# A change to a kernel

A Trainium2 kernel in raw Bass. Each change is traced through the code before it is run; then its result is given, and at the end why.

## The inputs

From the reference program:

~~~python
D_MODEL = 1024
BATCH = 1
SEQ = 2048
DEPTH = 1
HEAD_DIM = 64
MIX_WIDTH = D_MODEL
FOX_HEADS = (MIX_WIDTH // 2) // HEAD_DIM
SWA_Q_HEADS = (MIX_WIDTH // 2) // HEAD_DIM
SWA_KV_HEADS = 2
SWA_GROUP = SWA_Q_HEADS // SWA_KV_HEADS
WINDOW = 128
Q_BLOCK = 128
ROPE_THETA = 10000.0
RMS_EPS = 1e-6
FOX_W = FOX_HEADS * HEAD_DIM
SWA_W = SWA_Q_HEADS * HEAD_DIM
SWA_KV_W = SWA_KV_HEADS * HEAD_DIM
IN_SIZES = (FOX_W, FOX_W, FOX_W, FOX_HEADS, FOX_W, SWA_W, SWA_KV_W, SWA_KV_W, SWA_W)
IN_WIDTH = FOX_W * 4 + FOX_HEADS + SWA_W * 2 + SWA_KV_W * 2
N_META = 16
MIX_WIDTH_2 = D_MODEL
ATTN_WIDTH = MIX_WIDTH_2 // 2
HGRN_WIDTH = MIX_WIDTH_2 - ATTN_WIDTH
ATTN_HEADS = 8
ATTN_HEAD_DIM = ATTN_WIDTH // ATTN_HEADS
KV_RANK = 128
IDX_HEADS = 4
IDX_DIM = 64
TOPK_MAX = 256
HGRN_EXPAND = 128
HGRN_HEADS = HGRN_WIDTH // HGRN_EXPAND
HGRN_CHUNK = 64
REL_BUCKETS = 32
REL_MAX_DIST = 128
DN_ALPHA = (2 * DEPTH) ** 0.25
DN_BETA = (8 * DEPTH) ** -0.25
EPS = 1e-6
def setup_inputs(seed=0):
    out = dict(first_inputs(seed))
    for name, value in second_inputs(seed + 1).items():
        if name != "x":
            out[name + "_2"] = value
    return out
def setup_inputs(seed=0):
    import zlib
    import numpy as np
    out = dict(_drawn_inputs(seed))
    spreads = {}
    factors = {'sinks': 8.0,
     'meta_tokens_2': 6.66,
     'rel_bias_2': 8.0,
     'kv_norm_g_2': 8.0,
     'hgrn_norm_g_2': 2.851,
     'ln_b_2': 2.676}
    for name, (base, spread) in spreads.items():
        noise = np.random.default_rng([zlib.crc32(name.encode()), seed]).standard_normal(out[name].shape)
        drawn = base * np.exp(spread * noise) if base else spread * noise
        out[name] = __import__('jax').numpy.asarray(drawn.astype(out[name].dtype))
    for name, factor in factors.items():
        out[name] = (out[name] * factor).astype(out[name].dtype)
    return out
~~~

## The kernel

This version passes the check below. Parts that the changes do not touch are left out, as marked.

~~~python
import numpy as np
from contextlib import ExitStack
import concourse.bass as bass
from concourse import mybir
F32 = mybir.dt.float32
F32R = mybir.dt.float32r
BF16 = mybir.dt.bfloat16
I32 = mybir.dt.int32
ALU = mybir.AluOpType
ACT = mybir.ActivationFunctionType
AX = mybir.AxisListType
ds = bass.ds
P = 128
S = 2048
D = 1024
NT = S // P
DC = D // P
NMETA = 16
E = NMETA + S
# ... lines 20 to 22 left out
        self.eng, self.sem, self.at, self.lap, self.base = eng, sem, 0, 0, 0
    def up(self, ins):
        ins.then_inc(self.sem, 1)
        self.at += 1
        return ins
    def settle(self):
        self.eng.wait_ge(self.sem, self.lap + self.at)
    def enter(self, i, per):
        self.base, self.per, self.lap = self.at, per, i * per
    def leave(self, laps):
        assert self.at - self.base == self.per, (self.at - self.base, self.per)
        self.lap = 0
        self.at = self.base + self.per * laps
class Memory:
    def __init__(self, nc, own, used):
        self.nc, self.own, self.used = nc, own, used
    def sb(self, name, shape, dt=F32):
        return self.own.enter_context(self.nc.sbuf_tensor(name, shape, dt))
    def ps(self, name, shape, dt=F32):
        return self.own.enter_context(self.nc.psum_tensor(name, shape, dt))
    def sem(self, name):
        self.used.append(self.nc.alloc_semaphore(name=name))
        return self.used[-1]
# ... lines 46 to 51 left out
def stage_modulate(nc, used, x, c, w_ada, b_ada, g_pre, g_post, hT, gate_row, positions, inv_freq, turns):
    hT_hi, hT_lo = hT
    HALF = 12
# ... lines 55 to 66 left out
        ident = m.sb("identA", [P, P])
        ones = m.sb("onesA", [P, P])
# ... lines 69 to 75 left out
        pos, ang, turn, red = (m.sb(n, [P, 512]) for n in ("pos", "ang", "turn", "red"))
# ... lines 77 to 83 left out
        s_x = [m.sem(f"a_x_loaded{i}") for i in range(4)]
        s_const = m.sem("a_constants_made")
        s_sig = m.sem("a_sigmoid_of_c")
# ... lines 87 to 92 left out
        s_std = m.sem("a_root")
# ... lines 94 to 99 left out
        s_dve = m.sem("a_dve_own")
        s_gp = m.sem("a_pool_own")
# ... lines 102 to 282 left out
        self.products = self.full
RING = 4
# ... lines 285 to 287 left out
        self.before = before
    def tile(self):
        return self.i * self.pt + self.t0
# ... lines 291 to 298 left out
def stage_project(nc, used, tag, hT, w, jobs, forget=None):
# ... lines 300 to 309 left out
        if any(j.pieces is not None for j in jobs):
# ... lines 311 to 333 left out
        s_tick = m.sem(tag + "tick")
# ... lines 335 to 376 left out
            def load(job, n, pl):
                sp.wait_ge(s_split, pl.tile())
                if job.pieces is None:
                    sp.dma_start(w_raw[:, :, 0:job.width], wv[:, :, ds(n * job.width + job.first, job.width)]
                                 ).then_inc(s_raw, 16)
                else:
                    (a0, a1), *rest = job.pieces[n]
                    sp.dma_start(w_raw[:, :, 0:a1 - a0], wv[:, :, a0:a1]).then_inc(s_raw, 16)
                    if rest:
                        (b0, b1), = rest
                        sp.dma_start(w_raw[:, :, a1 - a0:a1 - a0 + b1 - b0], wv[:, :, b0:b1]).then_inc(s_rest, 16)
# ... lines 388 to 550 left out
H = 8
def make_masks(gp, own_, ident, mask_diag=None, mask_prev=None):
    own_.up(gp.memset(ident, 0.0))
    own_.settle()
    own_.up(gp.affine_select(out=ident, in_=ident, compare_op=ALU.not_equal, fill=1.0, base=0,
                             pattern=[[-1, P]], channel_multiplier=1))
# ... lines 557 to 569 left out
def stage_out(nc, used, tag, gated_T, part, gates, w_out, rows_in, rows_out, gate_row=None, ln=None):
# ... lines 571 to 573 left out
    with ExitStack() as own:
# ... lines 575 to 596 left out
        s_x = [m.sem(n_(f"rows_loaded{i}")) for i in range(2)]
        s_sig = m.sem(n_("sigmoid"))
# ... lines 599 to 602 left out
        s_ssq, s_var, s_std = m.sem(n_("ssq")), m.sem(n_("var")), m.sem(n_("root"))
        s_res = [m.sem(n_(f"result{i}")) for i in range(2)]
        s_st = [m.sem(n_(f"stored{i}")) for i in range(2)]
        s_dve = m.sem(n_("dve_own"))
# ... lines 607 to 750 left out
def stage_turn(nc, used, rows, meta, blocks, hT_meta, HT):
    NB = 4
    with ExitStack() as own:
        m = Memory(nc, own, used)
        ident = m.sb("identT", [P, P])
# ... lines 756 to 758 left out
        s_x = [m.sem(f"t_rows_loaded{j}") for j in range(NB)]
# ... lines 760 to 762 left out
        s_m, s_const, s_gp = m.sem("t_meta_loaded"), m.sem("t_identity"), m.sem("t_pool_own")
        s_st = m.sem("t_blocks_stored")
        s_mt, s_mh, s_ml = m.sem("t_meta_turned"), m.sem("t_meta_high"), m.sem("t_meta_low")
        block = own.enter_context(nc.Block())
        @block.sync
        def _(sp):
            sp.dma_start(mt[:], meta[:, :]).then_inc(s_m, 16)
            with sp.Fori(0, NT // NB) as i:
                for j in range(NB):
                    sp.wait_ge(s_tr[j], i)
                    sp.dma_start(xt[:, j, :], rows[ds(i * (NB * P) + j * P, P), :]).then_inc(s_x[j], 16)
        @block.gpsimd
        def _(gp):
            own_ = Tally(gp, s_gp)
            own_.up(gp.memset(ident[:], 0.0))
            own_.settle()
            gp.affine_select(out=ident[:], in_=ident[:], compare_op=ALU.not_equal, fill=1.0, base=0,
                             pattern=[[-1, P]], channel_multiplier=1).then_inc(s_const, 1)
            for b in range(2, NT // NB):
                for j in range(NB):
                    gp.wait_ge(s_lo[j], b + 1)
                for part in range(2):
                    gp.dma_start(HT[part, b - 2], blocks[part][b][:].bitcast(F32)).then_inc(s_st, 16)
            gp.wait_ge(s_st, 64)
        @block.tensor
        def _(pe):
            pe.wait_ge(s_const, 1)
            pe.wait_ge(s_m, 16)
            for k in range(DC):
                last = pe.transpose(pT[:, NB - 1, k * NMETA:(k + 1) * NMETA], mt[:, k * P:(k + 1) * P],
                                    ident[0:NMETA, 0:NMETA])
            last.then_inc(s_mt, 1)
            pe.wait_ge(s_ml, 1)
            with pe.Fori(0, NT // NB) as i:
                for j in range(NB):
                    pe.wait_ge(s_x[j], i * 16 + 16)
                    pe.wait_ge(s_lo[j], i)
                    for k in range(DC):
                        last = pe.transpose(pT[:, j, k * P:(k + 1) * P], xt[:, j, k * P:(k + 1) * P], ident[:])
                    last.then_inc(s_tr[j], 1)
        @block.scalar
        def _(act):
            act.wait_ge(s_mt, 1)
            act.activation(hT_meta[0][:], pT[:, NB - 1, 0:DC * NMETA].rearrange("p (k r) -> p k r", k=DC),
                           ACT.Copy).then_inc(s_mh, 1)
            for i in range(NT // NB):
                for j in range(NB):
                    act.wait_ge(s_tr[j], i + 1)
                    act.activation(blocks[0][i][:, :, j * P:(j + 1) * P],
                                   pT[:, j, :].rearrange("p (k r) -> p k r", k=DC), ACT.Copy).then_inc(s_hi, 1)
        @block.vector
        def _(v):
            v.wait_ge(s_mh, 1)
            v.tensor_tensor(hT_meta[1][:], pT[:, NB - 1, 0:DC * NMETA].rearrange("p (k r) -> p k r", k=DC),
                            hT_meta[0][:].bitcast(F32), ALU.subtract).then_inc(s_ml, 1)
            for i in range(NT // NB):
                for j in range(NB):
                    at = slice(j * P, (j + 1) * P)
                    v.wait_ge(s_hi, i * NB + j + 1)
                    v.tensor_tensor(blocks[1][i][:, :, at], pT[:, j, :].rearrange("p (k r) -> p k r", k=DC),
                                    blocks[0][i][:, :, at].bitcast(F32), ALU.subtract).then_inc(s_lo[j], 1)
# ... lines 824 to 993 stand in the diff
            v.wait_ge(s_c, 32)
            v.tensor_tensor(lp[:], lraw[:], lraw[:], ALU.subtract).then_inc(s_lb0, 1)
            v.wait_ge(s_lb1, 1)
            own_.up(v.reciprocal(linv[:], lexp[:]))
            own_.settle()
            own_.up(v.tensor_tensor(lp[:], lexp[:], linv[:], ALU.mult))
            own_.settle()
            own_.up(v.tensor_tensor(lb[:], lp[:], lp[:], ALU.subtract))
# ... lines 1002 to 1125 stand in the diff
RANK = 128
BUCKETS = 32
NE = NT + 1
BAND = P + 96 + NMETA
BACK = BAND - P - NMETA
PITCH = 368
def bucket_table():
    exact = BUCKETS // 2
    dist = np.maximum(P + BACK + NMETA - 1 - np.arange(PITCH), 0)
    large = exact + (np.log(np.maximum(dist, 1).astype(np.float32) / np.float32(exact)) / np.float32(np.log(128 / exact))
# ... lines 1136 to 1147 left out
def stage_lift(nc, used, CK, CKm, kv_norm_g, w_uk, w_uv, rel_bias, tables, KTs, VE, BVs, QT, QTs):
    with ExitStack() as own:
        m = Memory(nc, own, used)
        ident = m.sb("identL", [P, P])
        c, sq = m.sb("cL", [P, E]), m.sb("sqL", [P, E])
        scale = m.sb("scaleL", [P, 2, 512])
        g, eps = m.sb("gL", [P, 1]), m.sb("epsL", [P, 1])
# ... lines 1155 to 1157 left out
        cT = m.sb("cTL", [P, E])
        rb, ones, rbB = m.sb("rbL", [BUCKETS, H]), m.sb("onesL", [BUCKETS, P]), m.sb("rbBL", [BUCKETS, H, P])
# ... lines 1160 to 1168 left out
        s_in, s_const, s_gp, s_dve = (m.sem("l_" + n) for n in ("loaded", "constants", "pool_own", "dve_own"))
        s_bv, s_sq, s_ss, s_ln, s_std, s_cn = (m.sem("l_" + n) for n in (
            "bias_columns", "squares", "squares_summed", "log_mean_square", "inverse_root", "normalised"))
        s_tr, s_tc = m.sem("l_uk_turned"), m.sem("l_uk_copied")
        s_k, s_v, s_b = m.sem("l_keys"), m.sem("l_values"), m.sem("l_bias")
# ... lines 1174 to 1176 left out
        s_qh, s_ql = m.sem("l_queries_high"), m.sem("l_queries_low")
        s_kst, s_vst, s_bst = ([m.sem(f"l_{n}_stored{b}") for b in range(2)] for n in ("keys", "values", "bias"))
# ... lines 1179 to 1184 left out
        def _(sp):
# ... lines 1186 to 1215 left out
            for t in range(NE):
                rows, at = latent(t)
# ... lines 1218 to 1233 left out
        def _(v):
# ... lines 1235 to 1259 left out
            for t in range(NE):
                rows = latent(t)[0]
# ... lines 1262 to 1290 left out
        def _(pe):
# ... lines 1292 to 1315 left out
            for t in range(NE):
                rows, at = latent(t)
# ... lines 1318 to 1323 left out
NJ = S // QB4
# ... lines 1325 to 1329 left out
class Sweep:
# ... lines 1331 to 1361 left out
    def columns(self, h, j, kt):
        if self.heads[h].local:
            return max(0, kt - 4 * j) * P, min(QB4, (kt - 4 * j + 2) * P)
        return max(0, kt * P - self.meta - j * QB4), QB4
    def keys(self, j, kt):
# ... lines 1367 to 1378 left out
def stage_attend(nc, used, tag, heads, NB, rel=None, turns=None, sinks=None):
# ... lines 1380 to 1383 left out
    PVLAG, TAIL, SR, PR, MR = 2, 10, 3, 3, 6
    HALF = QB4 // 2
# ... lines 1386 to 1390 left out
    with ExitStack() as own:
        m = Memory(nc, own, used)
        n_ = lambda s: tag + s
        ident = m.sb(n_("ident"), [P, P])
# ... lines 1395 to 1413 left out
            bias = m.sb(n_("bias"), [P, 2, 3, BAND], F32R)
# ... lines 1415 to 1419 left out
            only = m.sb(n_("only"), [P, P])
        pM = m.ps(n_("pM"), [P, 2, QB4])
# ... lines 1422 to 1424 left out
        s_const = m.sem(n_("constants_made"))
        s_gp, s_dve = m.sem(n_("pool_own")), m.sem(n_("dve_own"))
# ... lines 1427 to 1430 left out
        s_v = [m.sem(n_(f"values_loaded{b}")) for b in range(NB)]
        s_z = [m.sem(n_(f"gates_loaded{b}")) for b in range(2)]
# ... lines 1433 to 1437 left out
        s_st = [m.sem(n_(f"output_stored{b}")) for b in range(2)]
# ... lines 1439 to 1489 left out
            def load_values(h):
                b = h % NB
                if h >= NB:
                    sp.wait_ge(s_pv, sw.head_unit0[h - NB + 1])
                if meta:
                    sp.dma_start(vv[0:NMETA, b, NT, 0:HD], heads[h].v[NT * P:E]).then_inc(s_v[b], 16)
                sp.dma_start(vv[:, b, 0:NT, 0:HD], heads[h].v[0:NT * P].rearrange("(t p) d -> p t d", p=P)
                             ).then_inc(s_v[b], 16)
# ... lines 1498 to 1879 left out
def stage_choose(nc, used, blocks, hT_meta, HT, w, strips, QI, KW, MK, MKT):
    CH = 512
    FREE = TOPK // P
    NQ = NT - FREE
# ... lines 1884 to 1886 left out
    RING, PER = 4, 6
# ... lines 1888 to 1890 left out
    products = [(n, q) for n, (z, s) in enumerate(tiles)
                for q in ([2 * z, 2 * z + 1] + ([4] if z == 0 and s.meta is not None else []))]
# ... lines 1893 to 1906 left out
    def group(i, kt):
        return range(kt, min(kt + 4, i + 2))
# ... lines 1909 to 1918 left out
        ident, causal = m.sb("identI", [P, P]), m.sb("causalI", [P, P])
# ... lines 1920 to 1923 left out
        key, bit, cand, low, mask = (m.sb(n + "I", [P, NQ], I32) for n in ("key", "bit", "cand", "low", "msk"))
        ones = m.sb("onesbI", [P, NQ], I32)
        T, bias, count, want, quota = (m.sb(n + "I", [P, NQ]) for n in ("T", "bias", "count", "want", "quota"))
# ... lines 1927 to 1934 left out
        eq, rank, one_row = shared[:, 0:2048], shared[:, 2048:4096], shared[:, 4096:5120].bitcast(BF16)
        turned = shared[:, 5120:6144].bitcast(BF16).rearrange("p (s a k) -> p s a k", s=4, a=4)
# ... lines 1937 to 1943 left out
        s_in, s_const, s_gp, s_dve, s_act = (m.sem("i_" + n) for n in (
            "weights_loaded", "constants", "pool_own", "dve_own", "act_own"))
# ... lines 1946 to 1950 left out
        s_mk, s_st = m.sem("i_mask"), m.sem("i_mask_stored")
        s_mt, s_mc = m.sem("i_mask_turned"), m.sem("i_mask_copied")
# ... lines 1953 to 2284 left out
def build_program(nc, x, c, positions, w_ada, b_ada, g_pre, w_in, b_fgate, sinks, w_out, g_post, meta_tokens,
# ... lines 2286 to 2289 left out
    def scratch(name, shape, dt=F32):
        return nc.dram_tensor("scratch_" + name, shape, dt, kind="Internal").ap()
    HALF = SCRATCH_ROW
    X1 = scratch("x1", (S, D))
    used = []
# ... lines 2295 to 2330 left out
    QH = scratch("qh", (HALF, S))
    FH, FHm = scratch("fh", (HALF, S)), scratch("fh_meta", (HALF, NMETA))
    IV, IVm = scratch("ih", (HALF, S)), scratch("ih_meta", (HALF, NMETA))
# ... lines 2334 to 2355 left out
        stage_choose(nc, used, [[pair[part] for pair in kept] for part in range(2)], hT_meta, HT, w_in_2, strips,
                     QI, KW, MK, MKT)
# ... lines 2358 to 2388 left out
~~~

## The check

Each version is built for the chip and then run in the instruction-level simulator with its race detector on. The run must end, and the outputs must be finite and agree with the reference within bounds. A version can fail by a data race, a semaphore race, a deadlock, NaN or inf, wrong values, a read of memory that it has not written, or a refusal by the build. The simulator fills memory that was never written with NaN and refuses most reads of bytes that still belong to an earlier tile.

## Change 1, to the kernel above

~~~diff
--- before.py
+++ after.py
@@ -824,170 +824,227 @@
 GH, GD = 4, 128
 LEVELS = [64, 32, 16, 8, 4, 2, 1]
 def stage_recur(nc, used, QH, FH, FHm, IV, IVm, lb_raw, norm_g, RR):
-    NI = 2 + len(LEVELS)
     NL = len(LEVELS)
     NG = NT // 4
+    seq = []
+    for a in range(0, GH, 2):
+        b, last = a + 1, a + 2 == GH
+        if a == 0:
+            seq += [("prepare", a), ("keys", a), ("queries", a), ("prepare", b), ("keys", b), ("queries", b),
+                    (0, a), (0, b), ("values", a), ("values", b)]
+        for l in range(1, NL + 1):
+            for h in (a, b):
+                seq.append((l, h))
+                if l == 1 and a:
+                    seq.append(("norm", h - 2))
+            if l == 4 and not last:
+                seq += [("prepare", a + 2), ("prepare", b + 2)]
+        seq += [("turn", a), ("turn", b), ("update", a), ("update", b)]
+        if last:
+            seq += [("out", a), ("out", b), ("norm", a), ("norm", b)]
+        else:
+            seq += [("keys", a + 2), ("keys", b + 2), ("out", a), ("queries", a + 2), (0, a + 2), ("out", b),
+                    ("queries", b + 2), (0, b + 2), ("values", a + 2), ("values", b + 2)]
+    order = {}
+    grid = product = 0
+    levels = {}
+    for step, h in seq:
+        if step in range(NL + 1) or step == "norm":
+            order[step, h] = grid
+            grid += 1
+        elif step in ("values", "turn", "update", "out"):
+            order[step, h] = product
+            product += NG
+    def rank(step, h):
+        return [x for s, x in seq if s == step].index(h)
+    def level_rank(l, h):
+        return [x for x in seq if x[0] in range(1, NL + 1)].index((l, h))
+    WIDE = [1 << l for l in range(NL)]
+    ROOM = {w: E if w <= NMETA // 2 else S for w in WIDE}
+    AT_PW, total = {}, 0
+    for w in WIDE:
+        AT_PW[2 * w] = total
+        total += ROOM[w] // (2 * w)
+    MERGED = 8
     with ExitStack() as own:
         m = Memory(nc, own, used)
         ident = m.sb("identG", [P, P])
-        sel = m.sb("selG", [P, 1 + NL, P], I32)
-        self_ = m.sb("selfG", [P, P])
-        raw_f, raw_q = m.sb("raw_fG", [P, E]), m.sb("raw_qG", [P, S])
-        F, kf, b = m.sb("FG", [P, E]), m.sb("kfG", [P, E]), m.sb("bG", [P, E])
-        sq, qf = m.sb("sqG", [P, S]), m.sb("qfG", [P, S])
-        reset = m.sb("resetG", [P, E], BF16)
-        X = m.sb("XG", [P, 3, E])
-        Z = [m.sb(f"ZG{j}", [P, S]) for j in range(3)]
-        Kd, QE = m.sb("KdG", [P, E]), m.sb("QEG", [P, S])
-        KdT, KdTm = m.sb("KdTG", [P, NT, P]), m.sb("KdTmG", [NMETA, P])
-        AT = m.sb("ATG", [P, NT, P])
-        St = m.sb("StG", [P, NT + 1, P])
-        Dl = m.sb("DlG", [P, NT])
-        V, Vm = m.sb("VG", [P, NT, P]), m.sb("VmG", [NMETA, P])
-        VT = m.sb("VTG", [P, E])
+        sel = m.sb("selG", [P, 5, P], I32)
+        self_ = m.sb("selfG", [P, 5, P])
+        two = lambda name, shape: [m.sb(f"{name}{b}", shape) for b in range(2)]
+        F, KS, PW, VT = two("FG", [P, E]), two("KSG", [P, E]), two("PWG", [P, total]), two("VTG", [P, E])
+        QF, QS, O, V, KdT, AT = (two(n, [P, S]) for n in ("QFG", "QSG", "OG", "VG", "KdTG", "ATG"))
+        St = two("StG", [P, NT + 1, P])
+        KdTm, Vm = two("KdTmG", [NMETA, P]), two("VmG", [NMETA, P])
         ones = m.sb("onesG", [P, P])
-        O, scale = m.sb("OG", [P, S]), m.sb("scaleG", [P, S])
-        eps = m.sb("epsG", [P, 1])
-        gn = m.sb("gnG", [P, 1])
+        eps, gn = m.sb("epsG", [P, 1]), m.sb("gnG", [P, 1])
         lraw, lexp, linv, lp, lb, oml = (m.sb(n, [P, GH]) for n in ("lraw", "lexp", "linv", "lp", "lbG", "omlG"))
         pG = m.ps("pGG", [P, 4, 4, P])
         pX = m.ps("pXG", [P, 2, 4, P])
         pM = m.ps("pMG", [P, 2, 512])
         s_c = m.sem("g_vectors_loaded")
-        s_rq, s_v = m.sem("g_qf_loaded"), m.sem("g_values_loaded")
-        s_const, s_gp, s_dve, s_act = (m.sem("g_" + n) for n in ("constants", "pool_own", "dve_own", "act_own"))
-        s_lb0, s_lb1, s_lb = m.sem("g_lb_zeroed"), m.sem("g_lb_exp"), m.sem("g_lb_made")
+        s_fl, s_ql, s_vl = ([m.sem(f"g_{n}_loaded{b}") for b in range(2)] for n in ("forget", "queries", "values"))
+        s_ident, s_zero, s_const, s_gp, s_dve = (m.sem("g_" + n) for n in ("identity", "products_blank", "constants", "pool_own", "dve_own"))
+        s_lb0, s_lb1 = m.sem("g_lb_zeroed"), m.sem("g_lb_exp")
         s_sig, s_sq = m.sem("g_sigmoid_f"), m.sem("g_sigmoid_q")
-        s_f, s_g, s_b = m.sem("g_f_made"), m.sem("g_log_f"), m.sem("g_b_made")
-        s_qk = m.sem("g_q_made")
-        s_D = m.sem("g_chunk_decay")
-        s_x, s_e, s_z = m.sem("g_difference"), m.sem("g_decay"), m.sem("g_decayed")
-        s_lv = [m.sem(f"g_level_product{k}") for k in range(4)]
-        s_pc = [m.sem(f"g_level_copied{k}") for k in range(4)]
-        s_px = [m.sem(f"g_product{k}") for k in range(2)]
-        s_xf = [m.sem(f"g_product_used{k}") for k in range(2)]
-        s_mt, s_mc, s_mu, s_m0 = (m.sem("g_meta_" + n) for n in ("turned", "copied", "product", "state"))
-        s_O = m.sem("g_o_squared")
-        s_ss, s_ln, s_std = m.sem("g_squares_summed"), m.sem("g_log_mean_square"), m.sem("g_inverse_root")
-        s_tick = [m.sem(f"g_tick{j}") for j in range(2)]
-        s_res, s_st = m.sem("g_result"), m.sem("g_stored")
-        VAL, TURN, UPD, OUT = 0, 4, 8, 12
+        s_qf, s_ki, s_qi = m.sem("g_queries_gated"), m.sem("g_keys_made"), m.sem("g_queries_decayed")
+        s_kup, s_qup = m.sem("g_keys_decayed"), m.sem("g_queries_and_blocks_decayed")
+        s_lv, s_pc = ([m.sem(f"g_level_{n}{k}") for k in range(4)] for n in ("product", "used"))
+        s_px, s_xf = ([m.sem(f"g_product{n}{k}") for k in range(2)] for n in ("", "_used"))
+        s_mv, s_mvc, s_mk, s_mkc = (m.sem("g_meta_" + n) for n in ("values", "values_copied", "keys", "keys_copied"))
+        s_mu, s_m0 = m.sem("g_meta_product"), m.sem("g_meta_state")
+        s_std, s_res = m.sem("g_inverse_root"), m.sem("g_result")
+        s_st = [m.sem(f"g_stored{b}") for b in range(2)]
+        def halves(t, w, room):
+            return t[:, 0:room].rearrange("p (n z k) -> p n z k", z=2, k=w)
+        def decays(b, w, z, room):
+            t = F[b] if w == 1 else PW[b][:, AT_PW[w]:AT_PW[w] + room // w]
+            return t[:, 0:room // w].rearrange("p (n z) -> p n z", z=2)[:, :, z:z + 1]
+        def group(step, h, g):
+            e = order[step, h] + g
+            return e % 2, e // 2
+        def columns(g):
+            return slice(512 * g, 512 * g + 512)
         block = own.enter_context(nc.Block())
         @block.sync
         def _(sp):
+            def load(h):
+                b, n = h % 2, h // 2
+                rows = slice(h * GD, (h + 1) * GD)
+                if n:
+                    sp.wait_ge(s_kup, level_rank(1, h - 2) + 1)
+                    sp.wait_ge(s_qup, level_rank(1, h - 2) + 1)
+                sp.dma_start(F[b][:, 0:S], FH[rows, :]).then_inc(s_fl[b], 16)
+                sp.dma_start(F[b][:, S:E], FHm[rows, :]).then_inc(s_fl[b], 16)
+                if n:
+                    sp.wait_ge(s_lv[3], order[0, h - 2] + 1)
+                sp.dma_start(QF[b][:], QH[rows, :]).then_inc(s_ql[b], 16)
+            def load_values(h):
+                b, n = h % 2, h // 2
+                rows = slice(h * GD, (h + 1) * GD)
+                if n:
+                    sp.wait_ge(s_mv, rank("values", h - 2) + 1)
+                sp.dma_start(VT[b][:, 0:S], IV[rows, :]).then_inc(s_vl[b], 16)
+                sp.dma_start(VT[b][:, S:E], IVm[rows, :]).then_inc(s_vl[b], 16)
+            load(0)
             with nc.allow_non_contiguous_dma(reason="a vector of 2 KB"):
                 sp.dma_start(lraw[:], lb_raw.rearrange("a (k p) -> p (a k)", p=P)).then_inc(s_c, 16)
             with nc.allow_non_contiguous_dma(reason="a vector of 512 bytes"):
                 sp.dma_start(gn[:], norm_g.rearrange("a p -> p a")).then_inc(s_c, 16)
-            with sp.Fori(0, GH) as h:
-                sp.wait_ge(s_qk, h)
-                sp.sem_inc(s_tick[0], 1)
-                sp.dma_start(raw_f[:, 0:S], FH[ds(h * GD, GD), :]).then_inc(s_rq, 16)
-                sp.dma_start(raw_f[:, S:E], FHm[ds(h * GD, GD), :]).then_inc(s_rq, 16)
-                sp.dma_start(raw_q[:], QH[ds(h * GD, GD), :]).then_inc(s_rq, 16)
-                sp.wait_ge(s_O, h)
-                sp.sem_inc(s_tick[0], 1)
-                sp.dma_start(VT[:, 0:S], IV[ds(h * GD, GD), :]).then_inc(s_v, 16)
-                sp.dma_start(VT[:, S:E], IVm[ds(h * GD, GD), :]).then_inc(s_v, 16)
+            load(1)
+            for h in range(2):
+                load_values(h)
+            for h in range(2, GH):
+                load(h)
+                load_values(h)
+            for n, h in enumerate(h for s, h in seq if s == "norm"):
+                for g in range(NG):
+                    sp.wait_ge(s_res, NG * n + g + 1)
+                    sp.dma_start(RR[h * GD:(h + 1) * GD, columns(g)], O[h % 2][:, columns(g)]).then_inc(s_st[h % 2], 16)
+            for b in range(2):
+                sp.wait_ge(s_st[b], 16 * NG * (GH // 2))
         @block.gpsimd
         def _(gp):
             own_ = Tally(gp, s_gp)
             own_.up(gp.memset(ident[:], 0.0))
-            own_.up(gp.memset(AT[:], 0.0))
-            own_.up(gp.memset(reset[:], 1.0))
-            own_.up(gp.memset(ones[:], 1.0))
+            own_.up(gp.memset(self_[:], 0.0))
             own_.up(gp.memset(eps[:], 1e-6))
             own_.settle()
-            own_.up(gp.memset(reset[:, 0:S].rearrange("p (c k) -> p c k", k=P)[:, :, 0:1], 0.0))
-            own_.up(gp.memset(reset[:, S:S + 1], 0.0))
             own_.up(gp.affine_select(out=ident[:], in_=ident[:], compare_op=ALU.not_equal, fill=1.0, base=0,
                                      pattern=[[-1, P]], channel_multiplier=1))
             own_.settle()
             own_.up(gp.tensor_copy(sel[:, 0, :], ident[:]))
-            for l, w in enumerate(LEVELS):
-                own_.up(gp.memset(self_[:], 0.0))
-                own_.settle()
-                for blk in range(P // (2 * w)):
-                    own_.up(gp.memset(self_[:, blk * 2 * w + w:(blk + 1) * 2 * w], 1.0))
-                own_.settle()
-                view = self_[:].rearrange("p (n z) -> p n z", z=2 * w)
+            own_.settle()
+            gp.sem_inc(s_ident, 1)
+            for b in range(2):
+                own_.up(gp.memset(AT[b][:], 0.0))
+            own_.up(gp.memset(ones[:], 1.0))
+            own_.settle()
+            gp.sem_inc(s_zero, 1)
+            for l in range(1, 5):
+                w = WIDE[l - 1]
+                view = self_[:, l].rearrange("p (n z) -> p n z", z=2 * w)
                 nb = P // (2 * w)
+                own_.up(gp.memset(view[:, :, w:2 * w], 1.0))
+                own_.settle()
                 own_.up(gp.affine_select(out=view, in_=view, compare_op=ALU.is_ge, fill=0.0, base=0,
                                          pattern=[[-2 * w, nb], [0, 2 * w]], channel_multiplier=1))
                 own_.settle()
                 own_.up(gp.affine_select(out=view, in_=view, compare_op=ALU.is_gt, fill=0.0, base=w,
                                          pattern=[[2 * w, nb], [0, 2 * w]], channel_multiplier=-1))
                 own_.settle()
-                own_.up(gp.tensor_copy(sel[:, 1 + l, :], self_[:]))
-                own_.settle()
-            gp.sem_inc(s_const, 1)
-            with gp.Fori(0, GH) as h:
-                for j in range(NI):
-                    gp.wait_ge(s_e, h * NI + j + 1)
-                    if j >= 2:
-                        l = j - 2
-                        if l < 3:
-                            for k in range(4):
-                                gp.wait_ge(s_lv[k], h * (NL + 1))
-                        else:
-                            gp.wait_ge(s_lv[3], h * (NL + 1) + (l - 3) + 2)
-                        w = LEVELS[l]
-                        vw = lambda t: t.rearrange("p (n z k) -> p n z k", z=2, k=w)
-                        x, z = vw(X[:, j % 3, 0:S]), vw(Z[j % 3][:])
-                        gp.tensor_tensor(z[:, :, 0, :], vw(kf[:, 0:S])[:, :, 0, :], x[:, :, 0, :], ALU.mult
-                                         ).then_inc(s_gp, 1)
-                        gp.tensor_tensor(z[:, :, 1, :], vw(qf[:])[:, :, 1, :], x[:, :, 1, :], ALU.mult
-                                         ).then_inc(s_z, 1)
-                    elif j == 0:
-                        for k in range(2):
-                            gp.wait_ge(s_xf[k], h * 8)
-                        gp.tensor_tensor(Kd[:], kf[:], X[:, 0, :], ALU.mult).then_inc(s_z, 1)
-                    else:
-                        gp.tensor_tensor(QE[:], qf[:], X[:, 1, 0:S], ALU.mult).then_inc(s_z, 1)
-                gp.wait_ge(s_res, h + 1)
-                gp.dma_start(RR[ds(h * GD, GD), :], O[:]).then_inc(s_st, 16)
-            gp.wait_ge(s_st, 16 * GH)
+                own_.up(gp.tensor_copy(sel[:, l, :], self_[:, l]))
+                own_.settle()
+                gp.sem_inc(s_const, 1)
+            for step, h in seq:
+                if step not in range(1, NL + 1):
+                    continue
+                b, w = h % 2, WIDE[step - 1]
+                room = ROOM[w]
+                if w == 1:
+                    gp.wait_ge(s_ki, rank("keys", h) + 1)
+                else:
+                    gp.wait_ge(s_kup, level_rank(step - 1, h) + 1)
+                    gp.wait_ge(s_qup, level_rank(step - 1, h) + 1)
+                gp.wait_ge(s_lv[3], order[step, h] + 1)
+                keys = halves(KS[b], w, room)[:, :, 0, :]
+                gp.tensor_tensor(keys, keys, decays(b, w, 1, room).to_broadcast([P, room // (2 * w), w]), ALU.mult
+                                 ).then_inc(s_kup, 1)
         @block.scalar
         def _(act):
             act.wait_ge(s_lb0, 1)
             act.activation(lexp[:], lp[:], ACT.Exp).then_inc(s_lb1, 1)
-            with act.Fori(0, GH) as h:
-                act.wait_ge(s_rq, h * 48 + 48)
-                act.activation(F[:], raw_f[:], ACT.Sigmoid).then_inc(s_sig, 1)
-                act.activation(sq[:], raw_q[:], ACT.Sigmoid).then_inc(s_sq, 1)
-                act.wait_ge(s_f, h + 1)
-                act.activation(F[:], F[:], ACT.Ln).then_inc(s_g, 1)
-                act.wait_ge(s_b, h + 1)
-                act.activation(Dl[:], b[:, 0:S].rearrange("p (c k) -> p c k", k=P)[:, :, P - 1], ACT.Exp
-                               ).then_inc(s_D, 1)
-                def product_out(e, dst):
-                    k = e % 2
-                    act.wait_ge(s_px[k], h * 8 + e // 2 + 1)
-                    act.activation(dst, pX[:, k], ACT.Copy).then_inc(s_xf[k], 1)
-                for e in range(VAL, VAL + NG):
-                    product_out(e, V[:, 4 * e:4 * e + 4, :])
-                for j in range(NI):
-                    act.wait_ge(s_x, h * NI + j + 1)
-                    at = slice(0, E) if j == 0 else slice(0, S)
-                    act.activation(X[:, j % 3, at], X[:, j % 3, at], ACT.Exp).then_inc(s_e, 1)
-                    if j == 3:
-                        for e in range(TURN, TURN + NG):
-                            product_out(e, KdT[:, 4 * (e - TURN):4 * (e - TURN) + 4, :])
-                        act.wait_ge(s_mt, h + 1)
-                        act.activation(Vm[:], pM[0:NMETA, 0, P:2 * P], ACT.Copy)
-                        act.activation(KdTm[:], pM[0:NMETA, 0, 0:P], ACT.Copy).then_inc(s_mc, 1)
-                act.wait_ge(s_st, h * 16)
-                for e in range(OUT, OUT + NG):
-                    product_out(e, O[:, 512 * (e - OUT):512 * (e - OUT) + 512].rearrange("p (t d) -> p t d", d=P))
-                act.wait_ge(s_xf[0], h * 8 + 8)
-                act.wait_ge(s_xf[1], h * 8 + 8)
-                act.activation(sq[:], O[:], ACT.Square).then_inc(s_O, 1)
-                act.wait_ge(s_ss, h + 1)
-                act.wait_ge(s_res, h)
-                act.activation(scale[:], pG[:].rearrange("p k c t -> p (k c t)"), ACT.Ln, bias=eps[:, 0:1], scale=1.0 / GD
-                               ).then_inc(s_ln, 1)
-                act.wait_ge(s_ln, h + 1)
-                act.activation(scale[:], scale[:], ACT.Exp, scale=-0.5).then_inc(s_std, 1)
+            def product_out(step, h, g, dst):
+                k, n = group(step, h, g)
+                act.wait_ge(s_px[k], n + 1)
+                act.activation(dst, pX[:, k].rearrange("p c t -> p (c t)"), ACT.Copy).then_inc(s_xf[k], 1)
+            for step, h in seq:
+                b = h % 2
+                if step == "prepare":
+                    act.wait_ge(s_fl[b], 32 * (h // 2) + 32)
+                    act.activation(F[b][:], F[b][:], ACT.Sigmoid).then_inc(s_sig, 1)
+                    act.wait_ge(s_ql[b], 16 * (h // 2) + 16)
+                    act.activation(O[b][:], QF[b][:], ACT.Sigmoid).then_inc(s_sq, 1)
+                elif step == "values":
+                    for g in range(NG):
+                        product_out(step, h, g, V[b][:, columns(g)])
+                    act.wait_ge(s_mv, rank(step, h) + 1)
+                    act.activation(Vm[b][:], pM[0:NMETA, 0, P:2 * P], ACT.Copy).then_inc(s_mvc, 1)
+                elif step == "turn":
+                    for g in range(NG):
+                        product_out(step, h, g, KdT[b][:, columns(g)])
+                    act.wait_ge(s_mk, rank(step, h) + 1)
+                    act.activation(KdTm[b][:], pM[0:NMETA, 0, 0:P], ACT.Copy).then_inc(s_mkc, 1)
+                elif step == "out":
+                    if h >= 2:
+                        act.wait_ge(s_st[b], 16 * NG * (h // 2))
+                    if h + 2 < GH:
+                        act.wait_ge(s_qf, rank("prepare", h + 2) + 1)
+                    for g in range(NG):
+                        k, n = group(step, h, g)
+                        act.wait_ge(s_px[k], n + 1)
+                        act.activation(O[b][:, columns(g)], pX[:, k].rearrange("p c t -> p (c t)"), ACT.Copy)
+                        act.activation(KdT[b][:, columns(g)], pX[:, k].rearrange("p c t -> p (c t)"), ACT.Square
+                                       ).then_inc(s_xf[k], 1)
+                elif step == "norm":
+                    u = order[step, h]
+                    scale = St[b][:, 0:NT].rearrange("p t d -> p (t d)")
+                    for g in range(NG):
+                        act.wait_ge(s_lv[g], u + 1)
+                        act.activation(scale[:, columns(g)], pG[:, g].rearrange("p c t -> p (c t)"), ACT.Ln,
+                                       bias=eps[:, 0:1], scale=1.0 / GD).then_inc(s_pc[g], 1)
+                    for g in range(NG):
+                        act.wait_ge(s_pc[g], u + 1)
+                        act.activation(scale[:, columns(g)], scale[:, columns(g)], ACT.Exp, scale=-0.5).then_inc(s_std, 1)
+                elif step in range(1, NL + 1) and WIDE[step - 1] > MERGED:
+                    u, w = order[step, h], WIDE[step - 1]
+                    for g in range(NG):
+                        act.wait_ge(s_lv[g], u + 1)
+                        for at in range(0, P, 2 * w):
+                            last = act.activation(
+                                AT[b][at:at + w, columns(g)].rearrange("p (c t) -> p c t", t=P)[:, :, at + w:at + 2 * w],
+                                pG[at:at + w, g, :, at + w:at + 2 * w], ACT.Copy)
+                        last.then_inc(s_pc[g], 1)
         @block.vector
         def _(v):
             own_ = Tally(v, s_dve)
@@ -1002,124 +1059,148 @@
             own_.settle()
             own_.up(v.tensor_scalar(oml[:], lb[:], -1.0, 1.0, ALU.mult, ALU.add))
             own_.settle()
-            v.wait_ge(s_const, 1)
-            PER = 1 + 1 + NL + (NT - NG)
-            with v.Fori(0, GH) as h:
-                own_.enter(h, PER)
-                col = ds(h, 1)
-                v.wait_ge(s_sig, h + 1)
-                own_.up(v.tensor_scalar(F[:], F[:], oml[:, col], lb[:, col], ALU.mult, ALU.add))
-                own_.settle()
-                v.tensor_scalar(kf[:], F[:], -1.0, 1.0, ALU.mult, ALU.add).then_inc(s_f, 1)
-                v.wait_ge(s_sq, h + 1)
-                v.scalar_tensor_tensor(qf[:], raw_q[:], GD ** -0.5, sq[:], ALU.mult, ALU.mult).then_inc(s_qk, 1)
-                v.wait_ge(s_g, h + 1)
-                v.tensor_tensor_scan(b[:], reset[:], F[:], 0.0, ALU.mult, ALU.add).then_inc(s_b, 1)
-                v.wait_ge(s_b, h + 1)
-                def difference(j):
-                    v.wait_ge(s_z, h * NI + max(0, j - 2))
-                    x = X[:, j % 3, :]
-                    if j == 0:
-                        c3 = lambda t: t[:, 0:S].rearrange("p (c k) -> p c k", k=P)
-                        own_.up(v.tensor_tensor(c3(x), c3(b)[:, :, P - 1:P].to_broadcast([P, NT, P]), c3(b),
-                                                ALU.subtract))
-                        v.tensor_tensor(x[:, S:E], b[:, E - 1:E].to_broadcast([P, NMETA]), b[:, S:E], ALU.subtract
-                                        ).then_inc(s_x, 1)
-                    elif j == 1:
-                        v.tensor_copy(x[:, 0:S], b[:, 0:S]).then_inc(s_x, 1)
-                    else:
-                        w = LEVELS[j - 2]
-                        vw = lambda t: t.rearrange("p (n z k) -> p n z k", z=2, k=w)
-                        xb, bb = vw(x[:, 0:S]), vw(b[:, 0:S])
-                        ref = bb[:, :, 0, w - 1:w].to_broadcast([P, S // (2 * w), w])
-                        own_.up(v.tensor_tensor(xb[:, :, 0, :], ref, bb[:, :, 0, :], ALU.subtract))
-                        v.tensor_tensor(xb[:, :, 1, :], bb[:, :, 1, :], ref, ALU.subtract).then_inc(s_x, 1)
-                def level(l):
-                    for k in range(NG):
-                        v.wait_ge(s_lv[k], h * (NL + 1) + l + 1)
-                        v.sem_inc(s_tick[1], 1)
-                        v.copy_predicated(AT[:, 4 * k:4 * k + 4, :],
-                                          sel[:, l:l + 1, :].to_broadcast([P, 4, P]), pG[:, k]).then_inc(s_pc[k], 1)
-                for j in range(3):
-                    difference(j)
-                level(0)
-                difference(3)
-                v.wait_ge(s_mu, h + 1)
-                v.tensor_copy(St[:, 0, :], pM[:, 1, 0:P]).then_inc(s_m0, 1)
-                v.wait_ge(s_m0, h + 1)
-                v.wait_ge(s_D, h + 1)
-                for c in range(NT):
-                    e = UPD + c // 4
-                    if c % 4 == 0:
-                        v.wait_ge(s_px[e % 2], h * 8 + e // 2 + 1)
-                    ins = v.scalar_tensor_tensor(St[:, c + 1, :], St[:, c, :], Dl[:, c:c + 1], pX[:, e % 2, c % 4, :],
-                                                 ALU.mult, ALU.add)
-                    if c % 4 == 3:
-                        ins.then_inc(s_xf[e % 2], 1)
-                        v.wait_ge(s_xf[e % 2], h * 8 + e // 2 + 1)
-                    else:
-                        own_.up(ins)
-                        own_.settle()
-                for l in range(1, NL + 1):
-                    level(l)
-                    if l + 3 < NI:
-                        difference(l + 3)
-                v.wait_ge(s_std, h + 1)
-                v.sem_inc(s_tick[1], 1)
-                v.scalar_tensor_tensor(O[:], O[:], gn[:, 0:1], scale[:], ALU.mult, ALU.mult).then_inc(s_res, 1)
-                own_.leave(GH)
+            def level(l, h):
+                b, u = h % 2, order[l, h]
+                w = WIDE[l - 1]
+                if l == 0 or w <= MERGED:
+                    if l == 0 and h < 2:
+                        v.wait_ge(s_zero, 1)
+                    if l and h == 0:
+                        v.wait_ge(s_const, l)
+                    for g in range(NG):
+                        v.wait_ge(s_lv[g], u + 1)
+                        v.copy_predicated(AT[b][:, columns(g)].rearrange("p (c t) -> p c t", t=P),
+                                          sel[:, l:l + 1, :].to_broadcast([P, 4, P]), pG[:, g]).then_inc(s_pc[g], 1)
+                if l == 0:
+                    return
+                room = ROOM[w]
+                out = PW[b][:, AT_PW[2 * w]:AT_PW[2 * w] + room // (2 * w)].unsqueeze(2)
+                if l > 1:
+                    v.wait_ge(s_qup, level_rank(l - 1, h) + 1)
+                v.tensor_tensor(out, decays(b, w, 0, room), decays(b, w, 1, room), ALU.mult)
+                v.wait_ge(s_lv[3], u + 1)
+                late = halves(QS[b], w, S)[:, :, 1, :]
+                v.tensor_tensor(late, late, decays(b, w, 0, S).to_broadcast([P, S // (2 * w), w]), ALU.mult
+                                ).then_inc(s_qup, 1)
+            for step, h in seq:
+                b = h % 2
+                if step in range(NL + 1):
+                    level(step, h)
+                elif step == "prepare":
+                    v.wait_ge(s_sig, rank(step, h) + 1)
+                    own_.up(v.tensor_scalar(F[b][:], F[b][:], oml[:, h:h + 1], lb[:, h:h + 1], ALU.mult, ALU.add))
+                    v.wait_ge(s_sq, rank(step, h) + 1)
+                    v.scalar_tensor_tensor(QF[b][:], QF[b][:], GD ** -0.5, O[b][:], ALU.mult, ALU.mult).then_inc(s_qf, 1)
+                elif step == "keys":
+                    own_.settle()
+                    if h >= 2:
+                        v.wait_ge(s_mk, rank("turn", h - 2) + 1)
+                    v.tensor_scalar(KS[b][:], F[b][:], -1.0, 1.0, ALU.mult, ALU.add).then_inc(s_ki, 1)
+                elif step == "queries":
+                    v.wait_ge(s_qf, rank("prepare", h) + 1)
+                    if h >= 2:
+                        for g in range(NG):
+                            k, n = group("out", h - 2, g)
+                            v.wait_ge(s_px[k], n + 1)
+                    v.tensor_tensor(QS[b][:], QF[b][:], F[b][:, 0:S], ALU.mult).then_inc(s_qi, 1)
+                elif step == "update":
+                    if h >= 2:
+                        v.wait_ge(s_std, NG * (rank("norm", h - 2) + 1))
+                    v.wait_ge(s_mu, rank(step, h) + 1)
+                    v.tensor_copy(St[b][:, 0, :], pM[:, 1, 0:P]).then_inc(s_m0, 1)
+                    v.wait_ge(s_m0, rank(step, h) + 1)
+                    v.wait_ge(s_qup, level_rank(NL, h) + 1)
+                    for c in range(NT):
+                        k, n = group(step, h, c // 4)
+                        if c % 4 == 0:
+                            v.wait_ge(s_px[k], n + 1)
+                        col = AT_PW[P] + c
+                        ins = v.scalar_tensor_tensor(St[b][:, c + 1, :], St[b][:, c, :], PW[b][:, col:col + 1],
+                                                     pX[:, k, c % 4, :], ALU.mult, ALU.add)
+                        if c % 4 == 3:
+                            ins.then_inc(s_xf[k], 1)
+                            v.wait_ge(s_xf[k], n + 1)
+                        else:
+                            own_.up(ins)
+                            own_.settle()
+                elif step == "norm":
+                    for g in range(NG):
+                        v.wait_ge(s_std, NG * rank(step, h) + g + 1)
+                        v.scalar_tensor_tensor(O[b][:, columns(g)], O[b][:, columns(g)], gn[:, 0:1],
+                                               St[b][:, 4 * g:4 * g + 4].rearrange("p t d -> p (t d)"), ALU.mult, ALU.mult
+                                               ).then_inc(s_res, 1)
         @block.tensor
         def _(pe):
-            pe.wait_ge(s_const, 1)
-            with pe.Fori(0, GH) as h:
-                def level(l, lhsT, rhs):
-                    for k in range(NG):
-                        pe.wait_ge(s_pc[k], h * (NL + 1) + l)
+            def products(step, h, make, ready=None):
+                for g in range(NG):
+                    k, n = group(step, h, g)
+                    pe.wait_ge(s_xf[k], n)
+                    if ready is not None:
+                        ready(g)
+                    for c in range(4):
+                        last = make(k, 4 * g + c, c)
+                    last.then_inc(s_px[k], 1)
+            tile = lambda t: slice(t * P, (t + 1) * P)
+            pe.wait_ge(s_ident, 1)
+            for step, h in seq:
+                b = h % 2
+                if step in range(NL + 1):
+                    u = order[step, h]
+                    if step == 0:
+                        pe.wait_ge(s_ki, rank("keys", h) + 1)
+                        pe.wait_ge(s_qf, rank("prepare", h) + 1)
+                    elif step == 1:
+                        pe.wait_ge(s_qi, rank("queries", h) + 1)
+                    else:
+                        pe.wait_ge(s_kup, level_rank(step - 1, h) + 1)
+                        pe.wait_ge(s_qup, level_rank(step - 1, h) + 1)
+                    queries = QF[b] if step == 0 else QS[b]
+                    for g in range(NG):
+                        pe.wait_ge(s_pc[g], u)
                         for c in range(4):
-                            at = slice((4 * k + c) * P, (4 * k + c + 1) * P)
-                            last = pe.matmul(pG[:, k, c, :], lhsT=lhsT[:, at], rhs=rhs[:, at], start=True, stop=True)
-                        last.then_inc(s_lv[k], 1)
-                def group(e, make):
-                    k = e % 2
-                    pe.wait_ge(s_xf[k], h * 8 + e // 2)
-                    for c in range(4):
-                        last = make(k, 4 * (e % 4) + c, c)
-                    last.then_inc(s_px[k], 1)
-                pe.wait_ge(s_ln, h)
-                pe.wait_ge(s_qk, h + 1)
-                pe.wait_ge(s_f, h + 1)
-                level(0, kf, qf)
-                pe.wait_ge(s_v, h * 32 + 32)
-                for e in range(VAL, VAL + NG):
-                    group(e, lambda k, t, c: pe.transpose(pX[:, k, c, :], VT[:, t * P:(t + 1) * P], ident[:]))
-                pe.wait_ge(s_z, h * NI + 1)
-                for e in range(TURN, TURN + NG):
-                    group(e, lambda k, t, c: pe.transpose(pX[:, k, c, :], Kd[:, t * P:(t + 1) * P], ident[:]))
-                pe.wait_ge(s_mc, h)
-                pe.transpose(pM[0:NMETA, 0, P:2 * P], VT[:, S:E], ident[:])
-                pe.transpose(pM[0:NMETA, 0, 0:P], Kd[:, S:E], ident[:]).then_inc(s_mt, 1)
-                pe.wait_ge(s_mc, h + 1)
-                pe.wait_ge(s_m0, h)
-                pe.matmul(pM[:, 1, 0:P], lhsT=KdTm[:], rhs=Vm[:], start=True, stop=True).then_inc(s_mu, 1)
-                for e in range(UPD, UPD + NG):
-                    group(e, lambda k, t, c: pe.matmul(pX[:, k, c, :], lhsT=KdT[:, t, :], rhs=V[:, t, :],
-                                                       start=True, stop=True))
-                for l in range(1, NL + 1):
-                    j = l + 1
-                    pe.wait_ge(s_z, h * NI + j + 1)
-                    level(l, Z[j % 3], Z[j % 3])
-                for k in range(4):
-                    pe.wait_ge(s_pc[k], h * (NL + 1) + NL + 1)
-                def out(k, t, c):
-                    pe.matmul(pX[:, k, c, :], lhsT=St[:, t, :], rhs=QE[:, t * P:(t + 1) * P], start=True, stop=False)
-                    return pe.matmul(pX[:, k, c, :], lhsT=V[:, t, :], rhs=AT[:, t, :], start=False, stop=True)
-                for e in range(OUT, OUT + NG):
-                    group(e, out)
-                pe.wait_ge(s_O, h + 1)
-                for k in range(NG):
-                    last = pe.matmul(pG[:, k].rearrange("p c t -> p (c t)"), lhsT=ones[:], rhs=sq[:, 512 * k:512 * (k + 1)],
-                                     start=True, stop=True)
-                last.then_inc(s_ss, 1)
+                            at = tile(4 * g + c)
+                            last = pe.matmul(pG[:, g, c, :], lhsT=KS[b][:, at], rhs=queries[:, at], start=True, stop=True)
+                        last.then_inc(s_lv[g], 1)
+                elif step == "values":
+                    pe.wait_ge(s_vl[b], 32 * (h // 2) + 32)
+                    products(step, h, lambda k, t, c: pe.transpose(pX[:, k, c, :], VT[b][:, tile(t)], ident[:]))
+                    pe.wait_ge(s_mvc, rank(step, h))
+                    pe.transpose(pM[0:NMETA, 0, P:2 * P], VT[b][:, S:E], ident[:]).then_inc(s_mv, 1)
+                elif step == "turn":
+                    pe.wait_ge(s_kup, level_rank(NL, h) + 1)
+                    products(step, h, lambda k, t, c: pe.transpose(pX[:, k, c, :], KS[b][:, tile(t)], ident[:]))
+                    pe.wait_ge(s_mkc, rank(step, h))
+                    pe.transpose(pM[0:NMETA, 0, 0:P], KS[b][:, S:E], ident[:]).then_inc(s_mk, 1)
+                elif step == "update":
+                    pe.wait_ge(s_mkc, rank("turn", h) + 1)
+                    pe.wait_ge(s_mvc, rank("values", h) + 1)
+                    pe.wait_ge(s_m0, rank(step, h))
+                    pe.matmul(pM[:, 1, 0:P], lhsT=KdTm[b][:], rhs=Vm[b][:], start=True, stop=True).then_inc(s_mu, 1)
+                    def turned(g):
+                        k, n = group("turn", h, g)
+                        pe.wait_ge(s_xf[k], n + 1)
+                    products(step, h, lambda k, t, c: pe.matmul(pX[:, k, c, :], lhsT=KdT[b][:, tile(t)], rhs=V[b][:, tile(t)],
+                                                                start=True, stop=True), turned)
+                elif step == "out":
+                    u = order[NL, h]
+                    pe.wait_ge(s_qup, level_rank(NL, h) + 1)
+                    for g in range(NG):
+                        pe.wait_ge(s_pc[g], u + 1)
+                    def state(g):
+                        k, n = group("update", h, g)
+                        pe.wait_ge(s_xf[k], n + 1)
+                    def out(k, t, c):
+                        pe.matmul(pX[:, k, c, :], lhsT=St[b][:, t, :], rhs=QS[b][:, tile(t)], start=True, stop=False)
+                        return pe.matmul(pX[:, k, c, :], lhsT=V[b][:, tile(t)], rhs=AT[b][:, tile(t)], start=False, stop=True)
+                    products(step, h, out, state)
+                elif step == "norm":
+                    u = order[step, h]
+                    for g in range(NG):
+                        k, n = group("out", h, g)
+                        pe.wait_ge(s_xf[k], n + 1)
+                        pe.wait_ge(s_pc[g], u)
+                        pe.matmul(pG[:, g].rearrange("p c t -> p (c t)"), lhsT=ones[:], rhs=KdT[b][:, columns(g)],
+                                  start=True, stop=True).then_inc(s_lv[g], 1)
 IH, ID = 4, 64
 TOPK = 256
 OFF = [P * i * (i + 1) // 2 for i in range(NT + 1)]
~~~

### Trace

1. The hunks, in order.
- Setup: `NI` goes; `seq`, `order`, `rank`, `level_rank` and `AT_PW` come in. Big tiles become pairs indexed by `h % 2`. `pG` (4 banks), `pX` (2) and `pM` (2) stay.
- Sync: loads double-buffered on `s_fl`, `s_ql`, `s_vl`; stores move here on `s_st[b]`.
- Pool: four level masks, `s_ident`/`s_zero`/`s_const`, then in-place decay of `KS`.
- Scalar: sigmoids, product copies, `AT` copies for wide levels, Ln/Exp into `St`.
- Vector: predicated copies, `PW` products, `QS` decay, state update, norm.
- Tensor: the same steps driven by `seq`.

2. Space. E = 2064. `PW` total is 1032+516+258+129+64+32+16 = 2047 words. The new tiles sum to about 189,900 B per partition: 5,632 for ident and masks, 3×16,512, 16,376, 98,304, 17,408 and about 2,700 of small ones. The removed set sums to about 192,260 B, so the stage shrinks. PSUM stays at 8 banks.

3. Arithmetic. `KS` = 1−F and `QS` = QF·F. At level 1 (w=1) pair (s=2n, t=2n+1) gives q_t·f_t·k_s, the right decay. Then early keys are multiplied by `decays(...,1,...)`, late queries by `decays(...,0,...)`, and `PW[2w]` is the product of both. Middle trip, w=8: room E gives 129 pairs, so the 16 meta keys are decayed to their end. At w=16 room is S, reading 128 of the 129 entries. Last, w=64: `PW[128]` has 16 columns, matching `col = AT_PW[P] + c`, c 0..15. All factors stay at most 1, so unselected scores are finite. Level 0 uses `QF`, hence no decay on the diagonal.

4. Masks. For l=1..4 the ones sit at columns w..2w; the two selects keep 2w·n ≤ p < 2w·n+w, early keys only. `sel` has 5 slots, indices 0..4. `MERGED = 8` sends w=16,32,64 to ScalarE, whose partition starts are 0/32/64/96, 0/64 and 0. Do those copies cover the late columns exactly? `at+w:at+2*w` with rows `at:at+w` does, and head 2 rewrites the same places, leaving the zeros.

5. Who fills `AT` and `ones` before use? `s_zero` is raised after a settle; VectorE waits for it at (0,0), and TensorE needs `s_pc` from that copy before reusing `pG` in level 0 of head 1. `eps` settles before `s_ident`. `s_const` counts 1..4 and is awaited as l by head 0.

6. `pG` handshake. Grid order: (0,0)=0, (0,1)=1, levels 2..15, (0,2)=16, (0,3)=17, (1,2)=18, norm0=19, (1,3)=20, norm1=21. TensorE waits `s_pc[g] >= u`. Both VectorE and ScalarE increment `s_pc`: can they fill one count for each other? Product u is made only after all u releases, and only one engine releases it, so increments are serial. The same chain orders ScalarE's level 5 `AT` writes behind VectorE's level 4 copies.

7. `pX` handshake. Each step takes 4 groups, so group e uses bank e%2, count e//2. TensorE waits `s_xf[k] >= n`; values, turn and out are released by ScalarE, update by VectorE. Out releases only on the Square, after the Copy. Serial again.

8. `KS`/`QS`. TensorE reads level l after `s_kup` and `s_qup` at `level_rank(l-1)+1`; Pool and VectorE write after `s_lv[3] >= order+1`, the last group. VectorE's `out` runs before its `s_lv` wait: is `PW[2w]` still read for head h−2? Pool's last read precedes `s_kup` of level 7, which TensorE's turn waits for, and VectorE's keys step waits for `s_mk`. Closed. A chained read of `PW[w]` waits on `s_qup`, which the Trainium skill's VectorE page calls for, since the drain does not protect a same-engine read. At l=1 the F write is settled in keys, and the QS write passes through `s_qi` and `s_lv`.

9. Reloads. `F[0]` for head 2 waits level 1 on both `s_kup` and `s_qup`, its last readers. `QF[0]` also waits `s_lv[3]` of level 0. `VT` waits `s_mv`, after every transpose. Two `F` DMAs share `s_fl[b]`, but the wait is for the full 32 or 64, and the later pair is issued only after the first was consumed.

10. `O`, `KdT`, `St`. Prepare 2 writes `O[0]`; out0 waits `s_qf >= 3` before overwriting. Out2 waits `s_st[0] >= 64`, the four stores of norm0. Squares go into `KdT[0]` after out's `s_px`, behind TensorE's update matmuls. The norm scale in `St[0]` is written after `s_lv` of norm0, behind out0 in TensorE order, whose matmuls complete in program order by the Trainium skill's TensorE page. Update2 waits `s_std >= 4` and follows norm0 on VectorE, which in between has waited on `s_qup` for its own later level increments of head 2.

11. `V`, `pM`. TensorE's update waits `s_mvc` and `s_mkc`. Could turn0's meta transpose hit bank 0 while ScalarE copies `Vm[1]`? Between them TensorE waits for `s_pc` from ScalarE's levels 5 and 6, later in ScalarE's queue than values1. Values2 follows update1, which waited `s_mkc >= 2`. Both cases close. Bank 1 is guarded by `s_m0`.

12. Deadlock at the head change. VectorE: keys2, keys3, then queries2 waits out0's `s_px`. TensorE's out0 needs updates (done), `s_pc` of level 7, and ScalarE draining out0, which needs only `s_qf` 3. Then (0,2) needs keys2 and `s_pc` 16. Out1 needs `s_qf` 4, already given by prepare3. Sync reaches its stores after load 3 and values 3, whose waits are met in level 1 and values1. Norm order 0,1,2,3 matches `s_res` counts 1..16. No cycle appears.

13. Weighing. No open fault was found. The riskiest new access is the `QS[b]` overwrite for head h+2 while out(h) may read it; the line `v.wait_ge(s_px[k], n + 1)` over all four groups closes it. The residual doubt lies in view forms such as `unsqueeze(2)` at the build. The forecast is a pass.

Verdict before the run: it passes the check (chance of passing: 84 in 100).

### Result

The version passed the check. It also gave the right result on a Trainium2 chip.

## Why change 1 passed

A near version failed with a data race:

~~~text
RaceCondition: Single-core race (core 0)
WRITE(OG0) without proper synchronization with prior op READ(OG0) that updates g_stored to 16, but this WRITE only waited on g_stored >= 0 since its last clear or decrement (8 increments before that are not counted). The prior op is SDMA packets on HWDGE queue of SP (qSPDynamicHW) engines 0,1,2,3,4,5,6,7,8,9,10,11,12,13,14,15 (#697 on engine 0).
Prior Instruction I-23725 :  SP DMACopy wait:S[g_result]>=1 out=[dt.float32@scratch_rr_set:[[2048, 128], [1, 512]]] in=[dt.float32@OG0_set:[[2048, 128], [1, 512]]] queue=qSPDynamicHW mode=Copy oob_is_err=True cce_op=AluOpType.bypass single_packet=False ant_dge_precooked=True  update:S[g_stored]+=16
[cut]
~~~

From that version to this one:

~~~diff
--- before.py
+++ after.py
@@ -894,5 +894,6 @@
         s_mv, s_mvc, s_mk, s_mkc = (m.sem("g_meta_" + n) for n in ("values", "values_copied", "keys", "keys_copied"))
         s_mu, s_m0 = m.sem("g_meta_product"), m.sem("g_meta_state")
-        s_std, s_res, s_st = m.sem("g_inverse_root"), m.sem("g_result"), m.sem("g_stored")
+        s_std, s_res = m.sem("g_inverse_root"), m.sem("g_result")
+        s_st = [m.sem(f"g_stored{b}") for b in range(2)]
         def halves(t, w, room):
             return t[:, 0:room].rearrange("p (n z k) -> p n z k", z=2, k=w)
@@ -940,6 +941,7 @@
                 for g in range(NG):
                     sp.wait_ge(s_res, NG * n + g + 1)
-                    sp.dma_start(RR[h * GD:(h + 1) * GD, columns(g)], O[h % 2][:, columns(g)]).then_inc(s_st, 16)
-            sp.wait_ge(s_st, 16 * GH * NG)
+                    sp.dma_start(RR[h * GD:(h + 1) * GD, columns(g)], O[h % 2][:, columns(g)]).then_inc(s_st[h % 2], 16)
+            for b in range(2):
+                sp.wait_ge(s_st[b], 16 * NG * (GH // 2))
         @block.gpsimd
         def _(gp):
@@ -1015,4 +1017,6 @@
                     act.activation(KdTm[b][:], pM[0:NMETA, 0, 0:P], ACT.Copy).then_inc(s_mkc, 1)
                 elif step == "out":
+                    if h >= 2:
+                        act.wait_ge(s_st[b], 16 * NG * (h // 2))
                     if h + 2 < GH:
                         act.wait_ge(s_qf, rank("prepare", h + 2) + 1)
~~~

The easiest place to break is the reuse of `O[b]` two heads later. Norm 0 finishes `O[0]`, the sync queue stores its four column blocks, and the "out" step of head 2 then copies new products into `O[0]`. Those stores only read, so no product, mask or state handshake reports their end. The line that holds is `act.wait_ge(s_st[b], 16 * NG * (h // 2))`: for heads 2 and 3 it asks for 64, the four stores of head 0 or 1.

The near version has no such wait on ScalarE. Its message names the prior read of `OG0`, a 512-column DMA issued after `S[g_result]>=1`, so head 0's first store, and a write that waited only for `g_stored >= 0`. The writer is not named; likely it is the "out" `ACT.Copy` of head 2.

The other half is the split into `s_st[b]`. With one semaphore, increments from head 1's stores could help reach 64 while a head 0 store is unfinished (not run). The deciding rule is from the Trainium skill's DMA page: only the full completion count shows that a DMA is done, and DMAs in flight that share a semaphore can fill each other's count. The message enforces the missing wait.

The trace in hindsight. The forecast was right. Step 10 decided it: "Out2 waits `s_st[0] >= 64`, the four stores of norm0" is the wait whose absence the near version's message reports; 16 × 4 × 1 = 64 agrees. The recount gives 189,920 B for the new tiles and 2047 words for `PW`; orders 16 to 21, `s_qf` 3 and 4, and `s_std` 4 also hold. Step 13 named the `QS[b]` overwrite as riskiest. That access is closed as described, but the near failure was in `O`, and the trace did not discuss why the store semaphore is split by parity. The result settles step 13's doubt about `unsqueeze(2)` at the build and step 12's search for a cycle. No step rested on left-out lines.

To carry over. When a change double-buffers a tile that a DMA stores from, check that the next compute write to the same buffer waits for all of that buffer's stores, on a semaphore that the other buffer's stores do not increment, or, if the two share one, for the full count of both buffers' stores issued on it.
